# A change to a kernel

A Trainium2 kernel in Tile. Each change is traced through the code before it is run; then its result is given, and at the end why.

## The inputs

From the reference program:

~~~python
D_MODEL = 1024
BATCH = 1
SEQ = 512
DEPTH = 2
MLA_HEADS = 8
MLA_NOPE = 64
MLA_ROPE = 32
MLA_V = 64
MLA_Q_RANK = 256
MLA_KV_RANK = 128
ROPE_BASE = 10000.0
Q_BLOCK = 128
POS_MAX_OFFSET = 4096
MLSTM_HEADS = 4
MLSTM_DH = 64
MLSTM_CHUNK = 64
M_INIT = -1e30
SSD_HEADS = 4
SSD_HEADDIM = 64
SSD_GROUPS = 2
SSD_HPG = SSD_HEADS // SSD_GROUPS
SSD_STATE = 128
SSD_CONV = 5
SSD_CHUNK = 128
MLA_OUT = MLA_HEADS * MLA_V
MLSTM_W = MLSTM_HEADS * MLSTM_DH
SSD_INNER = SSD_HEADS * SSD_HEADDIM
MIX_WIDTH = MLA_OUT + MLSTM_W + SSD_INNER
SSD_CONV_DIM = SSD_INNER + 2 * SSD_GROUPS * SSD_STATE
IN_SIZES = (MLA_Q_RANK, MLA_KV_RANK, MLA_ROPE,
            MLSTM_W, MLSTM_W, MLSTM_W, MLSTM_W, 4 * MLSTM_HEADS,
            SSD_INNER, SSD_CONV_DIM, 2 * SSD_HEADS)
IN_WIDTH = sum(IN_SIZES)
N_GROUPS = 4
EXPERTS_PER_GROUP = 4
N_EXPERTS = N_GROUPS * EXPERTS_PER_GROUP
TOP_K = 2
D_EXPERT = 256
DEEPNORM_ALPHA = (2 * DEPTH) ** 0.25
DEEPNORM_BETA = (8 * DEPTH) ** -0.25
def setup_inputs(seed=0):
    out = dict(first_inputs(seed))
    for name, value in second_inputs(seed + 1).items():
        if name != "x":
            out[name + "_2"] = value
    return out
def setup_inputs(seed=0):
    import zlib
    import numpy as np
    out = dict(_drawn_inputs(seed))
    spreads = {}
    factors = {'mla_q_norm': 8.0,
     'mla_kv_norm': 8.0,
     'mlstm_norm': 6.533,
     'ssd_conv_b': 3.964,
     'ssd_d': 8.0,
     'ssd_norm': 4.462,
     'router_group_b': 5.733,
     'router_expert_b': 7.81}
    for name, (base, spread) in spreads.items():
        noise = np.random.default_rng([zlib.crc32(name.encode()), seed]).standard_normal(out[name].shape)
        drawn = base * np.exp(spread * noise) if base else spread * noise
        out[name] = __import__('jax').numpy.asarray(drawn.astype(out[name].dtype))
    for name, factor in factors.items():
        out[name] = (out[name] * factor).astype(out[name].dtype)
    return out
~~~

## The kernel

This version passes the check below. Parts that the changes do not touch are left out, as marked.

~~~python
import math
from contextlib import ExitStack, nullcontext
import numpy as np
import concourse.bass as bass
import concourse.tile as tile
from concourse import mybir
from concourse._compat import with_exitstack
from concourse.masks import make_identity
F32 = mybir.dt.float32
F16 = mybir.dt.float16
BF16 = mybir.dt.bfloat16
I32 = mybir.dt.int32
AF = mybir.ActivationFunctionType
ALU = mybir.AluOpType
AX = mybir.AxisListType
PSUM = bass.MemoryType.PSUM
DRAM = bass.MemoryType.DRAM
P = 128
T = 512
NT = 4
D = 1024
KD = 8
DEPTH = 2
AS = 16.0
NEG = -1.0e30
ALPHA = (2 * DEPTH) ** 0.25
NEXP = 16
CAP = 104
def pow2(fan_in):
    return float(2 ** round(math.log2(8.0 * math.sqrt(fan_in))))
WS_IN = pow2(1024)
WS_UQ = pow2(256)
WS_UKV = pow2(128)
# ... lines 34 to 40 stand in the diff
        self.ctx, self.tc, self.nc, self.ap, self.out = ctx, tc, tc.nc, ap, out
        self.tap = tap or (lambda *a: None)
        p = lambda name, bufs, **k: ctx.enter_context(self.pool(name, bufs, **k))
        self.cst = p("cst", 1)
        self.wst = p("wst", 2)
        self.wsp = p("wsp", 4)
        self.xtp = p("xtp", 1)
        self.sm = p("sm", 2)
        self.ps = p("ps", 1, space=PSUM)
        self.drg = p("drg", 1, space=DRAM)
        self.xT = self.xT_tiles(self.xtp, "xT")
        self.xn = "xn"
        self.consts()
    def pool(self, name, bufs=1, **k):
        return self.tc.tile_pool(name=name, bufs=bufs, reuse_waits="tile", **k)
    def acc(self, name="acc", tag=None):
        self.turn = not getattr(self, "turn", False)
        return self.ps.tile([P, 512], F32, tag=tag or ("acc" if self.turn else "acm"), name=name, bufs=2)
    def pss(self, name="pss"):
        return self.ps.tile([P, 512], F32, tag="s", name=name, bufs=2)
    def psx(self, name="psx"):
        return self.ps.tile([P, 512], F32, tag="acm", name=name, bufs=2)
    def pso(self, name="pso", dt=F32, n=512):
        return self.ps.tile([P, n], dt, tag="o", name=name, bufs=2)
    def consts(self):
        nc, c = self.nc, self.cst
        self.idf = c.tile([P, P], F32, name="idf")
        make_identity(nc, self.idf)
        self.idh = c.tile([P, P], F16, name="idh")
        nc.vector.tensor_copy(self.idh, self.idf)
        self.idb = c.tile([P, P], BF16, name="idb")
        nc.vector.tensor_copy(self.idb, self.idf)
        with self.pool("ct", 1) as ct:
            self.masks(ct.tile([P, P], F32, name="rel"))
    def masks(self, rel):
        nc, c = self.nc, self.cst
        nc.gpsimd.iota(rel, pattern=[[1, P]], base=0, channel_multiplier=-1,
                       allow_small_or_imprecise_dtypes=True)
        self.m_lt = c.tile([P, P], F32, name="m_lt")
        nc.vector.tensor_scalar(self.m_lt, rel, 0.0, NEG, op0=ALU.is_lt, op1=ALU.mult)
        self.m_gt = c.tile([P, P], F32, name="m_gt")
        nc.vector.tensor_scalar(self.m_gt, rel, 0.0, NEG, op0=ALU.is_gt, op1=ALU.mult)
        self.m_ltb = c.tile([P, P], BF16, name="m_ltb")
        nc.vector.tensor_copy(self.m_ltb, self.m_lt)
        self.m_gtb = c.tile([P, P], BF16, name="m_gtb")
        nc.vector.tensor_copy(self.m_gtb, self.m_gt)
        sel = c.tile([8, 8], F16, name="sel0")
        nc.vector.tensor_scalar(sel, rel[:8, :8], 0.0, 256.0, op0=ALU.is_equal, op1=ALU.mult)
        self.sel = c.tile([8, 8, P], F16, name="sel")
        nc.vector.tensor_copy(self.sel, sel.unsqueeze(2).to_broadcast([8, 8, P]))
    def wstage(self, src, n, pool, bufs=2):
        st = pool.tile([P, 2048], F32, tag="wst", name="wst", bufs=bufs)
        self.nc.sync.dma_start(st[:, :n], src)
        return st
    def wpair(self, pool):
        return [pool.tile([P, 2048], F16, tag=i, name=i) for i in ("wh", "wl")]
    def wsplit(self, st, n, scale, pair, eng=None):
        nc = self.nc
        wh, wl = pair
        for a in range(0, n, 1024):
            b = min(n, a + 1024)
            nc.scalar.activation(wh[:, a:b], st[:, a:b], AF.Copy, scale=scale)
            (eng or nc.vector).scalar_tensor_tensor(wl[:, a:b], st[:, a:b], scale, wh[:, a:b],
                                                    op0=ALU.mult, op1=ALU.subtract)
        return wh, wl
    def wload(self, src, n, scale):
        return self.wsplit(self.wstage(src, n, self.wst), n, scale, self.wpair(self.wsp))
    def split(self, hi, lo, src, scale=1.0):
        nc = self.nc
        self.last_act = nc.scalar.activation(hi, src, AF.Copy, scale=scale)
        self.last_dve = nc.vector.scalar_tensor_tensor(lo, src, scale, hi, op0=ALU.mult, op1=ALU.subtract)
        return self.last_act.ins, self.last_dve.ins
    def mm3(self, out, ah, al, bh, bl, start, stop):
        mm = self.nc.tensor.matmul
        mm(out, ah, bh, start=start, stop=False)
        mm(out, ah, bl, start=False, stop=False)
        mm(out, al, bh, start=False, stop=stop)
    def rsqrt(self, name, a, n):
        nc = self.nc
        y = self.sm.tile([P, 32], F32, tag="rs_y", name=name)[:, :n]
# ... lines 121 to 134 left out
    def xT_tiles(self, pool, tag):
        return [pool.tile([P, KD, T], F16, tag=tag + i, name=tag + i) for i in "hl"]
# ... lines 137 to 164 left out
    def router(self, pool, l):
# ... lines 166 to 168 left out
        w = [pool.tile([P, KD, 20], F16, name="wr" + i) for i in "hl"]
# ... lines 170 to 182 left out
    def rms_x(self, pool, x, g):
        nc = self.nc
        xn = pool.tile([P, D], F32, tag=self.xn, name="xn", bufs=self.YT if self.xn == "yt" else 2)
# ... lines 186 to 237 left out
        ps = self.pso("mixT")
# ... lines 239 to 306 left out
    def params1(self, l):
        nc, c = self.nc, self.p1
        pr = {}
        for name, n in (("gq", 2), ("gkv", 1), ("cw", 6 * 6)):
# ... lines 311 to 317 left out
        ps = self.acc(name, tag)
# ... lines 319 to 452 left out
        L, I = rows
# ... lines 454 to 463 left out
        nc.vector.tensor_tensor(ub, I, cs_, op=ALU.subtract)
# ... lines 465 to 515 left out
        ps = self.pso("decb")
# ... lines 517 to 627 left out
        ps = self.pso("mxT")
# ... lines 629 to 635 left out
    def softmax_T(self, scores, scale, starts, halves):
        nc, out = self.nc, []
        for s in range(NT):
# ... lines 639 to 643 left out
            if halves:
                hl = self.ptile().bitcast(F16).rearrange("p (a t) -> p a t", a=2)
                nc.scalar.activation(hl[:, 0, c:], e[:, c:], AF.Copy)
                nc.vector.tensor_tensor(hl[:, 1, c:], e[:, c:], hl[:, 0, c:], op=ALU.subtract)
                e = hl
            out.append(e)
        return out
    def values(self, pool, tag, nh, d, h0, h1):
# ... lines 652 to 691 left out
    def ssd_conv(self, b, pr, xh, xl, cC, cD, sd, u):
        nc, p1, p2 = self.nc, self.q1, self.p2
        cw = pr["cw"].rearrange("p (b k) -> p b k", b=6)
# ... lines 695 to 703 left out
        nc.scalar.activation(y, xp[:, 0:T], AF.Identity, scale=cw[:, b, 0:1], bias=cw[:, b, 5:6])
        for k in range(1, 5):
            nc.vector.scalar_tensor_tensor(y, xp[:, k:k + T], cw[:, b, k:k + 1], y,
                                           op0=ALU.mult, op1=ALU.add)
        th = p2.tile([P, T], F32, tag="tmp", name="cvt", bufs=2)
        nc.scalar.activation(th, y, AF.Tanh, scale=0.5)
        dst = y if b < 2 else sd["bc"][:, b - 2]
        nc.vector.scalar_tensor_tensor(dst, th, 1.0, y, op0=ALU.add, op1=ALU.mult)
# ... lines 712 to 720 left out
    def ssd_gate(self, xh, xl, cC, sd, u):
        nc, p2, sz = self.nc, self.p2, sd["sz"]
        for t in range(NT):
# ... lines 724 to 729 left out
            th = p2.tile([P, 256], F32, tag="zth", name="zth")
            nc.scalar.activation(th, ps[:, :256], AF.Tanh, scale=0.5 * u)
            nc.vector.scalar_tensor_tensor(sz[:, t, :], th, 1.0, ps[:, :256], op0=ALU.add, op1=ALU.mult)
# ... lines 733 to 744 left out
        ps = self.pss("diag")
# ... lines 746 to 789 left out
        ps = self.blocks(B, C)
# ... lines 791 to 882 left out
        ps, c, U = self.psx("mlU"), 0, {}
# ... lines 884 to 900 left out
        ps = self.blocks(k[i][r], q[i][r])
# ... lines 902 to 971 left out
    def moe(self, l, cur):
        nc, tc = self.nc, self.tc
        with ExitStack() as es:
            mp = es.enter_context(self.pool("mp", 1))
            m2 = es.enter_context(self.pool("m2", 2))
# ... lines 977 to 996 left out
            msk = mp.tile([P, NT, NEXP], F32, name="msk")
            cmb = mp.tile([P, NT, NEXP], F32, name="cmb")
            mskh = mp.tile([P, NT, NEXP], F16, name="mskh")
# ... lines 1000 to 1023 left out
            for t in range(NT):
                for t2 in range(t + 1):
                    nc.tensor.matmul(ps[:, NEXP * t:NEXP * (t + 1)], self.tri if t2 == t else self.ones_h,
                                     mskh[:, t2], start=t2 == 0, stop=t2 == t)
            pos = mp.tile([P, NT, NEXP], F32, name="pos")
            nc.vector.tensor_copy(pos, ps[:, :NT * NEXP].rearrange("p (t e) -> p t e", t=NT))
            inb = mp.tile([P, NT, NEXP], F32, name="inb")
            nc.vector.scalar_tensor_tensor(inb, pos, float(CAP), msk, op0=ALU.is_lt, op1=ALU.mult)
            ovf = mp.tile([P, NT, NEXP], F32, name="ovf")
# ... lines 1033 to 1041 left out
            posm = mp.tile([P, NT, NEXP], F32, name="posm")
            nc.vector.scalar_tensor_tensor(posm, pos, 1.0, inb, op0=ALU.add, op1=ALU.mult)
            nc.vector.tensor_scalar(posm, posm, -1.0, None, op0=ALU.add)
            def onehots(e0):
                ohs = m2.tile([P, 2 * T], F16, tag="ohs", name="ohs")[:, :NT * 2 * CAP]
                ohs = ohs.rearrange("p (t e c) -> p t e c", t=NT, e=2)
                for e in range(2):
                    for t in range(NT):
                        nc.vector.tensor_scalar(ohs[:, t, e], self.iota_h[:, :CAP], posm[:, t, e0 + e:e0 + e + 1], None,
                                                op0=ALU.is_equal)
                return ohs
            def select(ohs, e):
                xt = [m2.tile([P, KD, P], F16, tag="xgt%d" % i, name="xgt%d" % i)[:, :, :CAP] for i in range(2)]
                for h in range(2):
                    for i in range(2):
                        ps = (self.pso, self.psx)[i]("sel")
                        for k in range(4):
                            c = (4 * h + k) * P
                            for t in range(NT):
                                nc.tensor.matmul(ps[:, k * CAP:(k + 1) * CAP], cur["xrow"][t][:, i, c:c + P], ohs[:, t, e],
                                                 start=t == 0, stop=t == NT - 1)
                        (nc.scalar.copy, nc.vector.tensor_copy)[i](xt[i][:, 4 * h:4 * h + 4],
                                                                   ps[:, :4 * CAP].rearrange("p (k t) -> p k t", k=4))
# ... lines 1065 to 1067 left out
            V = mp.tile([P, NT, NEXP, 5], F16, name="V")
            nc.gpsimd.memset(V[:, :, :, 4], 1.0)
            nc.vector.tensor_copy(V[:, :, :, 0], self.tok.unsqueeze(2).to_broadcast([P, NT, NEXP]))
            cr = mp.tile([P, NT, NEXP], F32, name="cr")
# ... lines 1072 to 1077 left out
            cov = mp.tile([P, NEXP, NT], F32, name="cov")
# ... lines 1079 to 1088 left out
            def stage(n):
                while len(st) < min(n, 3 * NEXP):
# ... lines 1091 to 1095 left out
            def fetch(n, eng=None):
                while len(ws) < min(n, 3 * NEXP):
                    c = len(ws)
                    stage(c + 1)
                    ws.append(self.wsplit(st[c], 2048, WS_IN if c % 3 < 2 else WS_DN, keep(c), eng))
            def front(e, xt):
                return self.expert_in(lambda i: ws[3 * e + i], lambda k: (xt[0][:, k], xt[1][:, k]))
            fetch(2 * self.EW)
            stage(11)
            fetch(8)
            stage(13)
            sidx = mp.tile([P, 2, NEXP], I32, name="sidx")
            cw = mp.tile([P, NEXP], F32, name="cwt")
            row = mp.tile([P, NEXP], F32, name="row")
            def slots(e0, ohs):
                eg = slice(e0, e0 + 2)
                ps = self.pss("slots")
                for e in range(2):
                    for t in range(NT):
                        nc.tensor.matmul(ps[:CAP, 5 * e:5 * e + 5], ohs[:, t, e], V[:, t, e0 + e],
                                         start=t == 0, stop=t == 3)
                sl = m2.tile([P, 2, 5], F32, tag="sl", name="sl")[:CAP]
                nc.vector.tensor_copy(sl, ps[:CAP, :10].rearrange("p (e c) -> p e c", e=2))
                nc.vector.tensor_copy(sidx[:CAP, 0, eg], sl[:, :, 0])
                nc.vector.tensor_scalar(sl[:, :, 4], sl[:, :, 4], -1024.0, 1024.0, op0=ALU.mult, op1=ALU.add)
                nc.vector.tensor_tensor(row[:CAP, eg], sl[:, :, 4], sl[:, :, 0], op=ALU.add)
                nc.vector.tensor_copy(sidx[:CAP, 1, eg], row[:CAP, eg])
                nc.vector.tensor_tensor(cw[:CAP, eg], sl[:, :, 3], sl[:, :, 2], op=ALU.add)
                nc.vector.tensor_tensor(cw[:CAP, eg], cw[:CAP, eg], sl[:, :, 1], op=ALU.add)
                return nc.vector.tensor_scalar(cw[:CAP, eg], cw[:CAP, eg], 0.5 * us * us / 4096.0, None, op0=ALU.mult)
            def feats(xg):
                xt, n = [], xg.shape[0]
                for i in range(2):
                    pt = self.pso("xgT", F16, 1024)
                    for k in range(KD):
                        nc.tensor.transpose(pt[:, k * n:(k + 1) * n], xg[:, i * D + k * P:i * D + (k + 1) * P],
                                            self.idh[:n, :n])
                    s = m2.tile([P, KD, P], F16, tag="xgt%d" % i, name="xgt%d" % i)[:, :, :n]
                    nc.scalar.copy(s, pt[:, :KD * n].rearrange("p (k t) -> p k t", k=KD))
                    xt.append(s)
                return xt
            def gather(e):
                xg = self.xg.tile([P, 2 * D], F16, tag="xg", name="xg")[:CAP]
                nc.gpsimd.indirect_dma_start(out=xg, out_offset=None, in_=xr_d,
                                             in_offset=bass.IndirectOffsetOnAxis(ap=sidx[:CAP, 0, e:e + 1], axis=0))
                xgs[e] = xg
            def back(e, h):
                dn = ws[3 * e + 2]
                if e < NEXP - self.NL:
                    yt = m2.tile([P, D], F32, tag="yt", name="yt", bufs=self.YT)[:CAP]
                    def put(n, py):
                        nc.scalar.activation(yt[:, n * 512:(n + 1) * 512], py, AF.Copy, scale=1.0 / (AS * WS_DN))
                    self.expert_out(h, dn, put)
                    nc.gpsimd.indirect_dma_start(out=cur["res"], in_=yt, in_offset=None,
                                                 out_offset=bass.IndirectOffsetOnAxis(ap=sidx[:CAP, 1, e:e + 1], axis=0),
                                                 bounds_check=T - 1, oob_is_err=False, compute_op=ALU.add)
                    return
                y = self.ew[0].tile([P, 2, D], F16, tag="wst", name="y", bufs=3)[:CAP]
                oht = m2.tile([P, 2 * T], F16, tag="ohs", name="oht")[:CAP, :T]
                nc.vector.tensor_scalar(oht, self.iota_h[:CAP], row[:CAP, e:e + 1], None, op0=ALU.is_equal)
                def put(n, py):
                    s = slice(n * 512, (n + 1) * 512)
                    self.split(y[:, 0, s], y[:, 1, s], py, 1.0 / WS_DN)
                self.expert_out(h, dn, put)
                ys.append((oht, y))
            last = slots(0, ohs)
            xgs = {}
            gather(1)
            slots(2, onehots(2))
            ps = [p for p in front(0, xt[0])][0]
            with tc.issue_after(last.ins):
                fetch(9)
            gather(2)
            gather(3)
            xt.append(feats(xgs[1]))
            slots(4, onehots(4))
            ys, mx = [], []
            fetch(9)
            for e in range(NEXP):
                if e + 4 < NEXP:
                    gather(e + 4)
                if e + 2 < NEXP:
# ... lines 1178 to 1185 stand in the diff
                if e == NEXP - 2:
                    self.overflow(l, m2, oi, cov, xr_d, feats, mx)
                ps = nps
                if e % 2 == 0 and e + 6 < NEXP:
                    slots(e + 6, onehots(e + 6))
                if e == NEXP - self.NL - 1:
                    for t in range(NT):
                        x = self.xg.tile([P, D], F32, tag="xg", name="mx")
                        nc.gpsimd.dma_start(x, cur["res"][t * P:(t + 1) * P])
                        mx.append(x)
            self.xT = self.xT_tiles(self.xtp, "xT")
            nx = self.begin("mix1", l + 1) if l + 1 < DEPTH else self.begin("mix2", 0)
            gain = self.norm_gain(nx, self.ew[1], "wl")
            self.xn = "yt"
            g, b = self.ln_rows(self.ew[1], "ln2", l, nx["kind"], 1.0 / AS, "wh")
            for t, x in enumerate(mx):
                ps2 = []
                for h in range(2):
                    hs = slice(h * 512, (h + 1) * 512)
                    ps = (self.psx, self.pss)[h]("ysum")
                    ps2.append(ps)
                    for i, (oht, y) in enumerate(ys):
                        for j in range(2):
                            nc.tensor.matmul(ps, oht[:, t * P:(t + 1) * P], y[:, j, hs],
                                             start=i + j == 0, stop=False)
                    nc.tensor.matmul(ps, self.ida, x[:, hs], start=False, stop=True)
                with tc.issue_after(done[t == 1]) if t else nullcontext():
                    done = self.layernorm(x, ps2, 1.0 / AS, g, b)
                self.finish(nx, m2, t, x, gain)
                if t == 0:
                    first = self.last_dve.ins
            nx["after"] = (done[1], self.last_act.ins)
            nx["first"] = first
            self.xn = "xn"
            return nx
    def expert_in(self, gu, xk, tag="acc"):
        ps = self.acc("gu", tag)
        for k in range(KD):
            hi, lo = xk(k)
            if k == 0:
                ps = ps[:hi.shape[1]]
            if k % 4 == 0:
                wh, wl = gu(k // 4)
            s = slice((k % 4) * 512, (k % 4 + 1) * 512)
# ... lines 1230 to 1248 stand in the diff
            py = self.acc("ey", "acm")[:h[0].shape[2]]
            for k in range(2):
                s = slice(k * 1024 + n * 512, k * 1024 + (n + 1) * 512)
                self.mm3(py, h[0][:, k], h[1][:, k], dn[0][:, s], dn[1][:, s], k == 0, k == 1)
            put(n, py)
    def overflow(self, l, m2, oi, cov, rows, feats, sums):
        nc, tc = self.nc, self.tc
        n = nc.values_load(oi[:1, :1], min_val=0, max_val=2 * T)
        with tc.If(n > 0):
            with tc.For_i(0, NEXP, 1) as e:
                def load(src, scale):
                    w = [self.wsp.tile([P, 2048], F16, tag="w" + i, name="wo") for i in "hl"]
                    for h in (slice(0, D), slice(D, 2 * D)):
                        st = m2.tile([P, D], F32, tag="yt", name="wos", bufs=self.YT)
                        nc.sync.dma_start(st, src[:, h])
                        self.split(w[0][:, h], w[1][:, h], st, scale)
                    return w
                for t, x in enumerate(sums):
                    c = m2.tile([P, 1], F32, tag="ovc", name="ovc")
                    nc.vector.tensor_copy(c, cov[:, bass.ds(e, 1), t])
                    r = m2.tile([P, 2 * D], F16, tag="yt", name="ro", bufs=self.YT)
                    nc.sync.dma_start(r, rows[t * P:(t + 1) * P])
                    xt = feats(r)
                    def put(h, ps):
                        xs = x[:, h * 512:(h + 1) * 512]
                        nc.vector.scalar_tensor_tensor(xs, ps, 1.0 / (AS * WS_DN), xs, op0=ALU.mult, op1=ALU.add)
# ... lines 1275 to 1281 stand in the diff
        self.cs2 = c.tile([P, NT, 2, 32], F32, name="cs2")
        self.nc.sync.dma_start(self.cs2, self.ap["c_rope2"])
    def mixer2(self, l, cur):
        nc, tc = self.nc, self.tc
        with ExitStack() as es:
            b0 = es.enter_context(self.pool("b0", 1))
            self.mT = self.xT_tiles(b0, "mT")
            with self.pool("p2", 2) as self.p2, self.pool("b1", 1) as self.b1:
                self.ptp, self.npt = self.p2, (9, 2)
                self.mix2(l, cur)
            nx = self.begin("ffn2", l)
            self.proj_out(l, "w_out_2", cur, nx)
            return nx
    def mix2(self, l, cur):
        nc, b1 = self.nc, self.b1
        xh, xl = cur["xT"]
        u = 1.0 / (AS * WS_IN)
        gq = b1.tile([P, 6, 64], F32, name="qkg")
        self.bcast_row(gq.rearrange("p a b -> p (a b)"), self.ap["qk_g"][l], 384)
        co = self.cs2[:, :, 0, :]
        si = self.cs2[:, :, 1, :]
        def table(i):
            A = b1.tile([P, NT, 2, 64], F32, tag="tA", name="tA%d" % i, bufs=2)
            B = b1.tile([P, NT, 2, 64], F32, tag="tB", name="tB%d" % i, bufs=2)
            for j in range(2):
                if i < 3:
                    g1 = gq[:, 2 * i + j, 0:32].unsqueeze(1).to_broadcast([P, NT, 32])
                    g2 = gq[:, 2 * i + j, 32:64].unsqueeze(1).to_broadcast([P, NT, 32])
                    nc.gpsimd.tensor_tensor(A[:, :, j, 0:32], co, g1, op=ALU.mult)
                    nc.gpsimd.tensor_tensor(A[:, :, j, 32:64], co, g2, op=ALU.mult)
                    nc.gpsimd.tensor_tensor(B[:, :, j, 32:64], si, g1, op=ALU.mult)
                    nc.vector.scalar_tensor_tensor(B[:, :, j, 0:32], si, -1.0, g2, op0=ALU.mult, op1=ALU.mult)
                else:
                    nc.gpsimd.tensor_copy(A[:, :, j, 0:32], co)
                    nc.gpsimd.tensor_copy(A[:, :, j, 32:64], co)
                    nc.gpsimd.tensor_copy(B[:, :, j, 32:64], si)
                    nc.vector.tensor_scalar(B[:, :, j, 0:32], si, -1.0, None, op0=ALU.mult)
            return A, B
        def load(i):
            return [self.wload(self.ap["w2"][l, i, h], 2048, WS_IN) + (4,) for h in range(2)]
        def values(ch, nh, tag, h0, ps="acc"):
            v = self.values(b1, tag, nh, 512 // nh, h0, nh)
            return v, lambda t: self.put_values(v, t, self.tm_gemm(xh, xl, ch, 512, t, "gV2", ps), u)
        ti = table(3)
        w0 = load(0)
        with self.tc.issue_after(cur["first"]) if "first" in cur else nullcontext():
            v, vput = values(load(3), 8, "vv", 4, "acm")
        lag = 2 if "first" in cur else NT
        iq = self.qk_heads(xh, xl, w0, ti, False, True, u, lambda t: vput(t - lag) if t >= lag else None)
        wi = [self.wload(self.ap["w2i"][l], KD * 72, WS_IN) + (8,)]
        iw = b1.tile([P, NT, 8], F32, name="iw")
        ik = self.idx_key(xh, xl, wi, ti, u, iw)
        for t in range(NT - lag, NT):
            vput(t)
        sc = self.idx_scores(iq, ik, iw)
        qk_m = self.qk_heads(xh, xl, load(2), table(0), True, False, u)
        td = table(1)
        qk_0 = self.qk_heads(xh, xl, load(4), td, True, False, u)
        self.attend(qk_m, 4, v, range(4), None,
                    lambda h, o: self.put_head(h // 2, h, o))
        lam, sub = self.diff_lambda(l)
        dv, vput = values(load(6), 4, "dv", 4)
        for t in range(NT):
            vput(t)
        def dput(h, ot):
            i, m = divmod(h, 2)
            for half, o in enumerate(ot):
                o3 = o[:, :260].rearrange("p (t d) -> p t d", t=2)
                r = self.sm.tile([P, 2, 1], F32, tag="rcp", name="rcpd")
                nc.vector.reciprocal(r, o3[:, :, 128:129])
                if m == 0 and half == 0:
                    self.mo = b1.tile([P, NT, P], F32, tag="mo", name="mo")
                dst = self.mo[:, 2 * half:2 * half + 2]
                if m == 0:
                    nc.vector.tensor_tensor(dst, o3[:, :, :128], r.to_broadcast([P, 2, P]), op=ALU.mult)
                else:
                    nc.vector.tensor_scalar(r, r, lam, None, op0=ALU.mult)
                    for j in range(2):
                        nc.vector.scalar_tensor_tensor(dst[:, j], o3[:, j, :128], r[:, j], dst[:, j],
                                                       op0=ALU.mult, op1=ALU.add)
# ... lines 1362 to 1406 left out
    def rope(self, ra, ps, tab, t, na, nh):
        nc = self.nc
        A, B = tab
        x = ps.rearrange("p (a h d) -> p a h d", a=na, h=nh)
        rb = self.p2.tile([P, 512], F32, tag="rb", name="rb")[:, :na * nh * 64]
        rb4 = rb.rearrange("p (a h d) -> p a h d", a=na, h=nh)
        bc = lambda v, a, b: v[:, t, 0:na, a:b].unsqueeze(2).to_broadcast([P, na, nh, b - a])
# ... lines 1414 to 1527 left out
    def attend(self, qk, nh, v, vs, mask, put):
# ... lines 1529 to 1531 left out
        mx = p2.tile([P, NT, nh], F32, tag="mx2", name="mx2")
        for h in range(nh):
# ... lines 1534 to 1543 left out
        mrow = self.max_rows(mx, nh)
        for h in range(nh):
            r = slice(64 * (h % 2), 64 * (h % 2) + 64)
            def scores(s, ps, c):
# ... lines 1548 to 1550 left out
                nc.tensor.matmul(ps, self.sel[:nh, h, :], mrow[:nh, c:], start=False, stop=False)
# ... lines 1552 to 1568 left out
    def ffn2(self, l, cur):
        nc, tc = self.nc, self.tc
        with ExitStack() as es:
            fp = es.enter_context(self.pool("fp", 1))
            f2 = es.enter_context(self.pool("f2", 2))
            hh = fp.tile([P, 22, T], F16, name="fhh")
            hl = fp.tile([P, 22, T], F16, name="fhl")
            xh, xl = cur["xT"]
            us = 1.0 / (AS * WS_IN)
            for c in range(11):
# ... lines 1579 to 1585 left out
                for j in range(2):
# ... lines 1587 to 1592 left out
                    th = f2.tile([P, T], F32, tag="fth", name="fth")
                    nc.scalar.activation(th, pg, AF.Tanh, scale=0.5 * us)
                    nc.vector.scalar_tensor_tensor(th, th, 1.0, pg, op0=ALU.add, op1=ALU.mult)
                    nc.vector.tensor_tensor(th, th, pu, op=ALU.mult)
                    self.split(hh[:, f], hl[:, f], th, 0.5 * us * us * AS)
# ... lines 1598 to 1604 left out
            def mm(ps, w, k0, ks, t):
                for k in range(ks):
                    f = k0 + k
                    self.mm3(ps, hh[:, f, t * P:(t + 1) * P], hl[:, f, t * P:(t + 1) * P],
# ... lines 1609 to 1651 left out
def prepare(inp):
# ... lines 1653 to 1678 left out
    cw=[]
    for l in range(DEPTH):
        w=np.concatenate([i["ssd_conv_w"][l],i["ssd_conv_b"][l][None]],0)
        cw.append(w.reshape(6,6,128).transpose(2,1,0).reshape(128,36))
    o["p1_cw"]=np.stack(cw)
# ... lines 1684 to 1729 left out
~~~

## The check

Each version is built for the chip and then run in the instruction-level simulator with its race detector on. The run must end, and the outputs must be finite and agree with the reference within bounds. A version can fail by a data race, a semaphore race, a deadlock, NaN or inf, wrong values, a read of memory that it has not written, or a refusal by the build. The simulator fills memory that was never written with NaN and refuses most reads of bytes that still belong to an earlier tile. Tile gives a tile its slot at its first write; tiles of one tag take their slots in the order in which the code first writes them, while other ready work may be reordered; a deadlock over slots is found when the kernel is built. The race detector takes semaphore waits and drains, with what follows from them, as order. Queue order serves between TensorE's matmuls and transposes, except in the row-tile case below; on another engine it does not order a compute instruction's write after an earlier compute instruction's read, whatever the distance. It also counts as data races, when nothing orders them, two engines on one PSUM bank and 32-partition quadrant, reads included; two matmuls from different row tiles of one tiling mode into one bank and quadrant; and two Pool instructions in which different Q7 cores both read or both write the same 16 partitions, the cores being counted from each operand's start partition. A wait on an engine's compute instruction covers its earlier compute instructions. Most reads of SBUF or PSUM bytes last written under another tensor's name are refused, padding included.

## Change 1, to the kernel above

~~~diff
--- before.py
+++ after.py
@@ -34,7 +34,7 @@
 WS_DN = pow2(256)
 WS_FD = pow2(2816)
 class Kern:
-    YT = 4
+    YT = 3
     NL = 2
     EW = 3
     def __init__(self, ctx, tc, ap, out, tap=None):
@@ -1178,8 +1178,10 @@
                     xt.append(feats(xgs[e + 2]))
                 f = front(e + 1, xt[e + 1]) if e + 1 < NEXP else iter(())
                 nps = next(f, None)
-                h = self.expert_mid(m2, ps, cw[:CAP, e:e + 1])
+                h = self.expert_mid(m2, ps, cw[:CAP, e:e + 1]) if e < NEXP - 1 else nh
                 next(f, None)
+                if e == NEXP - 2:
+                    nh = self.expert_mid(m2, nps, cw[:CAP, e + 1:e + 2])
                 back(e, h)
                 with tc.issue_after(h[2][0]), tc.issue_after(h[2][1]):
                     fetch(3 * (e + 3) + 1 if e else 10)
@@ -1230,19 +1232,19 @@
             self.mm3(ps, hi, lo, wh[:, s], wl[:, s], k == 0, k == KD - 1)
             if k == 3:
                 yield ps
-    def expert_mid(self, m2, ps, c):
+    def expert_mid(self, m2, ps, c, o=""):
         nc = self.nc
         us = 1.0 / (AS * WS_IN)
         n = ps.shape[0]
-        th = m2.tile([P, 256], F32, tag="eth", name="eth")[:n]
+        th = m2.tile([P, 256], F32, tag=o + "eth", name="eth", bufs=1 if o else 2)[:n]
         nc.scalar.activation(th, ps[:, :256], AF.Tanh, scale=0.5 * us)
         nc.vector.scalar_tensor_tensor(th, th, 1.0, ps[:, :256], op0=ALU.add, op1=ALU.mult)
         nc.vector.scalar_tensor_tensor(th, th, c, ps[:, 256:], op0=ALU.mult, op1=ALU.mult)
         pt = self.pss("hT")
         for k in range(2):
             nc.tensor.transpose(pt[:, k * n:(k + 1) * n], th[:, k * P:(k + 1) * P], self.idf[:n, :n])
-        hh = m2.tile([P, 2, P], F16, tag="ehh", name="ehh")[:, :, :n]
-        hl = m2.tile([P, 2, P], F16, tag="ehl", name="ehl")[:, :, :n]
+        hh = m2.tile([P, 2, P], F16, tag=o + "ehh", name="ehh", bufs=1 if o else 2)[:, :, :n]
+        hl = m2.tile([P, 2, P], F16, tag=o + "ehl", name="ehl", bufs=1 if o else 2)[:, :, :n]
         return hh, hl, self.split(hh, hl, pt[:, :2 * n].rearrange("p (k t) -> p k t", k=2), AS)
     def expert_out(self, h, dn, put):
         for n in range(2):
@@ -1275,7 +1277,7 @@
                     for ps in self.expert_in(lambda i: load(self.ap["w_gu"][l, e, i], WS_IN),
                                              lambda k: (xt[0][:, k], xt[1][:, k]), "acm"):
                         pass
-                    h = self.expert_mid(m2, ps, c)
+                    h = self.expert_mid(m2, ps, c, "o")
                     self.expert_out(h, load(self.ap["w_dn"][l, e], WS_DN), put)
     def rope2_tables(self):
         c = self.cst
~~~

### Trace

1. The hunks in order.
 - `YT = 4` becomes `3`: the `bufs` count of tag `yt` in pool `m2`.
 - In the expert loop, expert 15's `expert_mid` moves into trip 14, ahead of `back(14, h)`. Trip 15 takes `nh`. This touches tags `eth`, `ehh`, `ehl`, PSUM tags `acc` and `s`, and column 15 of `cw`.
 - `expert_mid` gains a prefix `o`, with `bufs=1` when it is set and 2 otherwise.
 - `overflow` passes `"o"`, so it uses `oeth`, `oehh` and `oehl`.

2. Trips by hand.
 - Trip 0: `e < 15`, so `h = expert_mid(m2, ps, cw[:CAP, 0:1])`; the new branch is skipped and `back(0, h)` runs. Trip 7 is alike.
 - Trip 14: `f = front(15, xt[15])`; `nps = next(f)` returns after k=3; `h` is built from expert 14's `ps`; the second `next` runs k=4..7. Then `nh` is built from `nps`.
 - Trip 15: `front` is `iter(())`, `nps` is None, and `h` is `nh`. `ps` is not used.
 Could `nh` read a half-finished accumulation? `next(f, None)` issues the `stop` matmul first, and Tile makes ACT and DVE wait for the writes to that tile. The sum is complete.

3. Is `cw[:CAP, 15:16]` written by then? Slots for experts 14 and 15 come from `slots(e + 6, ...)` at e=8, which writes `eg = slice(14, 16)`. That call stands six trips earlier in the code. The pointer scalar is on partitions 0..103, like `th`.

4. SBUF slots of `ehh` and `ehl`, two each. At trip 14, `h` takes one slot. `nh` takes the other, last held by expert 13, whose last readers are the matmuls of `back(13)`, traced a trip earlier. So `nh`'s write waits only on earlier work. `back(14, h)` reads the other slot. Trip 15 allocates nothing here. Two live tiles in two slots is exactly enough, provided nothing else asks for a third before `back(15)`.

5. Something does run between: `overflow` at e=14, with `nh` live across it. Would it ask for an `ehh` slot four times per loop pass?
 - With the prefix it writes `oehh` and `oehl` instead, separate tags, so `nh` is neither overwritten nor waited on.
 - In the loop, t=0 writes `oehh`, and `expert_out` reads it. At t=1 the same slot is written after those matmuls, which stand earlier in the code. With one slot this serializes without a cycle. `oeth` is read by two transposes, which precede the next writer.
 - The next pass follows the full barrier at the back edge.

6. PSUM. Tag `acc`: at trip 14 expert 14's `ps` and `nps` are both live, two slots; both are freed by their `expert_mid`. Formerly `nps` stayed live across `overflow`; now it does not, so pressure falls. Tag `s`: the `hT` of 14 and of 15 are two tiles, each freed by its `split`. `overflow` also takes `hT` from `s`, serially. Tag `acm`: `expert_out` for 14 uses two banks in turn, each emptied by `put`. The bank of `nps` is read by ACT (`Tanh`) and then by DVE. The first DVE operation reads `th`, which `Tanh` writes, so it waits for ACT. The `split` pair is ordered likewise, because DVE reads `hi`.

7. `tc.issue_after(h[2][0]), tc.issue_after(h[2][1])` with `fetch` at trip 14: `h` is still expert 14's. Its split precedes everything the block traces, and the edges point backward. `fetch` there asks for `min(52, 48)`. At trip 15 the list already holds 48, so no instruction needs the edge to `nh`. Neither trip closes a cycle.

8. Weights: does the early `expert_mid` hold any longer? It reads no weights. Expert 15's gate and up matmuls were already before `back(14)`, and its down weights stay live across `overflow` either way. `keep(c)` is left out, but its calls come in the same order.

9. `yt` with three slots. Each `yt` is written by two `put` calls and read by one scatter. At e=3 the slot of e=0 is needed; its scatter stands earlier and waits for no later expert. The last is e=13.
 - Inside `overflow`, `r` is one slot and is read by `feats` before any load. Each `wos` is written by DMA and read by `split` at once, so one live tile suffices. Per t there are 1 + 4 + 2 = 7 requests, 28 per pass. Three does not divide 28; does that matter? The pool hands out freed slots, and every tile of a pass is dead at its end, with the barrier behind it, so no tile carries a slot number over.
 - `rms_x` takes `xn` under `yt` with `bufs=self.YT`, now also 3, so the counts agree. The same function works with two buffers when `self.xn` is `"xn"`. The body of `finish` is left out, but the printed calls request one row tile per t.

10. Sizes. `yt` loses 4096 bytes per partition. The new tags add 1024 + 512 + 512 = 2048. The pool shrinks by 2048 bytes, so there is no space question. The explicit `bufs=2` equals `m2`'s default.

11. Operands in `overflow`: `n = 128`, so the prefixed tiles are used whole; `c` is `[P, 1]`. No operand changes engine or dtype. For expert 15 the CAP slices give 104 rows, all written: hT columns 0..207, `ehh` columns 0..103 per k. No padding is read.

12. Values: the arithmetic for expert 15 is unchanged and only issued earlier. `overflow` adds into `mx`, which `expert_mid` does not touch. `ys` still gets experts 14 and 15 in order; `oht` and `y` are allocated where they were, inside `back`.

13. Weighing. The riskiest new access is the read of `nh`'s `ehh`/`ehl` in `back(15)` after the runtime loop. It is closed by `tag=o + "ehh"` together with the `"o"` argument in `overflow`. The three-slot `yt` is closed by short, program-ordered lifetimes. What remains is the unseen body of `finish`. A pass is forecast.

Verdict before the run: it passes the check (chance of passing: 86 in 100).

### Result

The version passed the check.

## Why change 1 passed

A near version deadlocked:

~~~text
DeadlockException: Deadlock detected!
Tile wst_6455 (needed by I-6456, InstDMACopy from kernel.py::93) is waiting for a slot of tag 'wst' (without tag= or offset=, a tile's tag is its name) of pool 'wst' (bufs=2); all of that tag's slots are held by wst_6315, wst_6323.
Tile ehh_5710 (needed by I-5619, BassTileConditionalBlock from kernel.py::1259) is waiting for a slot of tag 'ehh' (without tag= or offset=, a tile's tag is its name) of pool 'm2' (bufs=2); only 1 of that tag's slots is held (by ehh_5580), but this control-flow block can't start until as many are free as its body uses.
[cut]
~~~

From that version to this one:

~~~diff
--- before.py
+++ after.py
@@ -35,5 +35,5 @@
 WS_FD = pow2(2816)
 class Kern:
-    YT = 4
+    YT = 3
     NL = 2
     EW = 3
@@ -1233,9 +1233,9 @@
             if k == 3:
                 yield ps
-    def expert_mid(self, m2, ps, c):
+    def expert_mid(self, m2, ps, c, o=""):
         nc = self.nc
         us = 1.0 / (AS * WS_IN)
         n = ps.shape[0]
-        th = m2.tile([P, 256], F32, tag="eth", name="eth")[:n]
+        th = m2.tile([P, 256], F32, tag=o + "eth", name="eth", bufs=1 if o else 2)[:n]
         nc.scalar.activation(th, ps[:, :256], AF.Tanh, scale=0.5 * us)
         nc.vector.scalar_tensor_tensor(th, th, 1.0, ps[:, :256], op0=ALU.add, op1=ALU.mult)
@@ -1244,6 +1244,6 @@
         for k in range(2):
             nc.tensor.transpose(pt[:, k * n:(k + 1) * n], th[:, k * P:(k + 1) * P], self.idf[:n, :n])
-        hh = m2.tile([P, 2, P], F16, tag="ehh", name="ehh")[:, :, :n]
-        hl = m2.tile([P, 2, P], F16, tag="ehl", name="ehl")[:, :, :n]
+        hh = m2.tile([P, 2, P], F16, tag=o + "ehh", name="ehh", bufs=1 if o else 2)[:, :, :n]
+        hl = m2.tile([P, 2, P], F16, tag=o + "ehl", name="ehl", bufs=1 if o else 2)[:, :, :n]
         return hh, hl, self.split(hh, hl, pt[:, :2 * n].rearrange("p (k t) -> p k t", k=2), AS)
     def expert_out(self, h, dn, put):
@@ -1278,5 +1278,5 @@
                                              lambda k: (xt[0][:, k], xt[1][:, k]), "acm"):
                         pass
-                    h = self.expert_mid(m2, ps, c)
+                    h = self.expert_mid(m2, ps, c, "o")
                     self.expert_out(h, load(self.ap["w_dn"][l, e], WS_DN), put)
     def rope2_tables(self):
~~~

The easiest place to break is `overflow`. The call to `expert_mid` on `nps` at `e == NEXP - 2` makes `nh`. Its `ehh` and `ehl` slots stay held until `back(15, h)`, which comes after the conditional block.

The near version has the same early call, but `overflow` asks for the same tags. Its message states the rule: the block "can't start until as many are free as its body uses". Tag `ehh` has `bufs=2` and one slot is held, by `ehh_5580`, which is likely `nh`'s tile. The body's repeated `ehh` requests evidently count as two slots. The only reader that frees the held one stands behind the block, so the wait never ends. The `wst` line is likely a follow-on, since weight staging stops once its readers cannot proceed.

Here `self.expert_mid(m2, ps, c, "o")` makes the body use `oeth`, `oehh` and `oehl`, with `bufs=1 if o else 2`. Nothing outside the block takes those tags, so the demand of one each is met with `nh` still live. Inside the body each tile's readers stand before the next request of its tag, so one slot is enough.

`YT = 3` also holds. The `yt` tiles that precede the block belong to experts up to 13, whose scatters do not depend on it. It frees 4096 bytes per partition against 2048 for the new tags.

The trace in hindsight. The forecast was right. Step 5 decided it: it asked whether `overflow` would want a third `ehh` slot while `nh` is live, and closed that with the prefixed tags. It did not state the block-start rule, which comes from the message, as the message puts it: the block "can't start until as many are free as its body uses".

Step 9 rested on the left-out body of `finish` for the row tiles under `yt`, and step 8 on the left-out `keep(c)`. The pass settles for the simulator that three `yt` slots and the weight slots build without deadlock. The chip is not run.

When a tile is made before a Tile conditional block, is not used in it and is read after it, count its tag's slots held across the block by such tiles plus the slots the body uses under that tag; if they exceed `bufs`, the block cannot start while they are held, and separate tags in the body remove that wait.
